# A change to a kernel

A Trainium2 kernel in Tile. Each change is traced through the code before it is run; then its result is given, and at the end why.

## The inputs

From the reference program:

~~~python
D_MODEL = 1024
BATCH = 1
SEQ = 2048
DEPTH = 1
CHUNK = 64
Q_BLOCK = 128
EPS = 1e-6
D_MIX = D_MODEL
M_HEADS = 4
M_WIDTH = D_MIX // 2
M_HEAD_DIM = M_WIDTH // M_HEADS
CONV_WIDTH = 4
A_HEADS = 4
A_WIDTH = D_MIX - M_WIDTH
A_HEAD_DIM = A_WIDTH // A_HEADS
A_QK_DIM = A_HEAD_DIM // 2
IN_SIZES = (2 * M_WIDTH, M_WIDTH, M_WIDTH, M_HEADS, M_HEADS, A_WIDTH, A_WIDTH, A_WIDTH)
IN_COLS = sum(IN_SIZES)
IN_SPLITS = tuple(int(s) for s in np.cumsum(IN_SIZES)[:-1])
N_GROUPS = 4
EXPERTS_PER_GROUP = 8
N_EXPERTS = N_GROUPS * EXPERTS_PER_GROUP
TOP_K = 2
D_EXPERT = D_MODEL // 2
MOE_BLOCK = 256
kernel_name = 'hymba_mlstm_diffattn_hmoe_block'
_drawn_inputs = setup_inputs
def setup_inputs(seed: int = 0) -> dict:
    key = jax.random.key(seed)
    ks = jax.random.split(key, 24)
    nrm = jax.random.normal
    f32 = jnp.float32
    L = DEPTH
    gain = lambda k, n: 1.0 + 0.01 * nrm(k, (L, n), f32)
    return {
        'x': nrm(ks[0], (BATCH, SEQ, D_MODEL), f32),
        'norm1_w': gain(ks[1], D_MODEL),
        'w_in': nrm(ks[2], (L, D_MODEL, IN_COLS), f32) * D_MODEL ** -0.5,
        'b_igate': 0.1 * nrm(ks[3], (L, M_HEADS), f32),
        'b_fgate': jnp.linspace(3.0, 6.0, M_HEADS, dtype=f32)[None, :] + 0.1 * nrm(ks[4], (L, M_HEADS), f32),
        'conv_w': nrm(ks[5], (L, CONV_WIDTH, 2 * M_WIDTH), f32) * CONV_WIDTH ** -0.5,
        'conv_b': 0.01 * nrm(ks[6], (L, 2 * M_WIDTH), f32),
        'm_norm_w': gain(ks[7], M_HEAD_DIM),
        'q_norm_w': gain(ks[8], A_QK_DIM),
        'k_norm_w': gain(ks[9], A_QK_DIM),
        'lambda_q1': 0.1 * nrm(ks[10], (L, A_QK_DIM), f32),
        'lambda_k1': 0.1 * nrm(ks[11], (L, A_QK_DIM), f32),
        'lambda_q2': 0.1 * nrm(ks[12], (L, A_QK_DIM), f32),
        'lambda_k2': 0.1 * nrm(ks[13], (L, A_QK_DIM), f32),
        'a_norm_w': gain(ks[14], A_HEAD_DIM),
        'w_out': nrm(ks[15], (L, D_MIX, D_MODEL), f32) * D_MIX ** -0.5,
        'norm2_w': gain(ks[16], D_MODEL),
        'w_group': nrm(ks[17], (L, D_MODEL, N_GROUPS), f32) * D_MODEL ** -0.5,
        'b_group': 0.01 * nrm(ks[18], (L, N_GROUPS), f32),
        'w_expert': nrm(ks[19], (L, D_MODEL, N_EXPERTS), f32) * D_MODEL ** -0.5,
        'b_expert': 0.01 * nrm(ks[20], (L, N_EXPERTS), f32),
        'w_gate': nrm(ks[21], (L, N_EXPERTS, D_MODEL, D_EXPERT), f32) * D_MODEL ** -0.5,
        'w_up': nrm(ks[22], (L, N_EXPERTS, D_MODEL, D_EXPERT), f32) * D_MODEL ** -0.5,
        'w_down': nrm(ks[23], (L, N_EXPERTS, D_EXPERT, D_MODEL), f32) * D_EXPERT ** -0.5,
    }
def setup_inputs(seed=0):
    import zlib
    import numpy as np
    out = dict(_drawn_inputs(seed))
    spreads = {}
    factors = {'b_igate': 64.0,
     'conv_b': 4.506,
     'm_norm_w': 3.869,
     'q_norm_w': 5.106,
     'k_norm_w': 4.231,
     'lambda_q1': 5.857,
     'a_norm_w': 4.498,
     'norm2_w': 3.208,
     'b_group': 5.835,
     'b_expert': 4.807}
    for name, (base, spread) in spreads.items():
        noise = np.random.default_rng([zlib.crc32(name.encode()), seed]).standard_normal(out[name].shape)
        drawn = base * np.exp(spread * noise) if base else spread * noise
        out[name] = __import__('jax').numpy.asarray(drawn.astype(out[name].dtype))
    for name, factor in factors.items():
        out[name] = (out[name] * factor).astype(out[name].dtype)
    return out
~~~

## The kernel

This version passes the check below. Parts that the changes do not touch are left out, as marked.

~~~python
import math
import concourse.bass as bass
import concourse.tile as tile
from concourse import mybir
from concourse.bass import ds
F32 = mybir.dt.float32
F32R = mybir.dt.float32r
BF16 = mybir.dt.bfloat16
I32 = mybir.dt.int32
U32 = mybir.dt.uint32
AF = mybir.ActivationFunctionType
OP = mybir.AluOpType
# ... lines 13 to 16 left out
P = 128
NB = S // P
DC = D // P
H = 4
# ... lines 21 to 53 left out
M, Q = P // 2, P // 4
NEG = -1e30
def block_kernel(tc, a, out):
# ... lines 57 to 91 left out
    with tc.tile_pool(name="const", bufs=1) as cp, tc.tile_pool(name="dram", bufs=1, space=DRAM) as dp:
# ... lines 93 to 200 left out
        with tc.tile_pool(name="wa", bufs=1) as wap, tc.tile_pool(name="sa", bufs=2) as sx, \
                tc.tile_pool(name="pa", bufs=1, space=PSUM) as pp:
# ... lines 203 to 313 left out
        for j in range(2, 4):
            H4.append(wp.tile([P, 2048], F32R, name=f"H{j}"))
            L4.append(wp.tile([P, 2048], F32R, name=f"L{j}"))
# ... lines 317 to 320 left out
        sp = rr.__enter__()
# ... lines 322 to 674 left out
        for g in range(NS):
# ... lines 676 to 678 left out
            if g + 1 < NS:
# ... lines 680 to 682 left out
                if g % 2 == 0:
                    todo += spread(vo, *VO0, PR[4])
                    todo.append((0.46, 4, 9, lambda: load_hs(U + 2)))
                    if U + 1 < 32:
                        todo += spread(qk_atoms(U + 1, 0), *QK0, PR[4])
                else:
# ... lines 689 to 691 left out
                    todo.append((0.6, 4, 10, lambda: load_qt(U + 2)))
            todo += spread(pv_atoms(g), *PV, PR[2])
            todo += spread(ml_atoms(g), *ML, PR[3])
            if g % 2 == 0 and g > 0:
                todo.append((NRM, 5, 0, lambda: norms(U - 1)))
            if g % 4 == 0:
                todo.append((0.01, 6, 0, lambda: load_kv(g // 4 + 1)))
            if 5 <= i < 9:
                todo.append((LW[0], 7, 0, lambda: load_w(r + 1, i - 5)))
            if 6 <= i < 10:
                todo.append((LW[1], 7, 1, lambda: split_w(r + 1, i - 6)))
            if r == H - 1:
                if i in (10, 11):
                    todo.append((0.5, 7, 0, lambda: load_w(H, i - 6)))
                if i == 14:
                    todo.append((0.26, 7, 0, first_cat))
                if i == 15:
                    for part in (4, 5):
                        todo.append((FC[0], 7, 0, lambda part=part: split_w(H, part)))
                        todo.append((FC[0], 7, 1, lambda part=part: load_w(H, part + 2)))
# ... lines 712 to 731 left out
        def load(slot, j, wg, wu, wd, queue=nc.sync):
# ... lines 733 to 766 left out
        with tc.tile_pool(name="oo", bufs=2, reuse_waits="tile") as sp, \
                tc.tile_pool(name="po", bufs=1, space=PSUM, reuse_waits="tile") as pp:
# ... lines 769 to 816 left out
            before = sp.tile([P, P], BF16, name="before", bufs=1)
# ... lines 818 to 933 left out
                at = sp.tile([P, NE], F32, name="at")
# ... lines 935 to 977 left out
                    if i + 1 < NB and d in (4, 6):
                        turn_block(i + 1, d // 2 - 2)
                if i < NB - 1:
                    finish_block(i, py)
            i = NB - 1
            finish_half(i, py, 0)
            for d in range(DC):
                part(d, 1)
                if d == 0:
                    route_b(i - 1)
                if d == 4:
                    turn_x2(i, 0)
                if d == 6:
                    logits(i, 0, 4)
            finish_half(i, py, 1)
            turn_x2(i, 1)
            logits(i, 4, DC)
            route_a(i)
            normed(i)
            route_b(i)
            t3 = sp.tile([NE, 3, NE], F32, name="t3", bufs=1)
            V.scalar_tensor_tensor(t3, cnt[:NE, None, :].to_broadcast([NE, 3, NE]), float(HEAVY), m3, op0=OP.is_gt, op1=OP.mult)
            oc = sp.tile([NE, 8], F32, name="oc", bufs=1)
            V.tensor_reduce(oc[:, 0:3], t3, axis=AX.X, op=OP.add)
            taken, total, mine, rest, ka, kb, key, rank = (oc[:, j:j + 1] for j in range(8))
            V.tensor_scalar(rest, total, -1.0, float(NE - FIXED), op0=OP.mult, op1=OP.add)
            V.tensor_scalar(kb, taken, pcol[:, 1:2], total, op0=OP.subtract, op1=OP.mult)
            V.tensor_scalar(ka, taken, LEAD, rest, op0=OP.add, op1=OP.mult)
            V.tensor_scalar(ka, ka, kb, mine, op0=OP.add, op1=OP.mult)
            V.tensor_scalar(key, ka, kb, pcol[:, 2:3], op0=OP.subtract, op1=OP.add)
            o1 = sp.tile([NE, NE], F32, name="o1", bufs=1)
            V.tensor_scalar(o1, ident[:NE, :NE], key, None, op0=OP.mult)
            kr = pp.tile([P, 2, NE], F32, name="prk")
            T.matmul(kr[:NE, 0, :], ones32, o1, start=True, stop=True)
            V.tensor_scalar(o1, kr[:NE, 0, :], key, None, op0=OP.is_lt)
            V.tensor_reduce(rank, o1, axis=AX.X, op=OP.add)
            V.tensor_scalar(o1, io32[:NE], rank, None, op0=OP.is_equal)
            V.tensor_tensor(t3[:, 0, :], cnt[:NE], m3[:, 2, :], OP.mult)
            V.tensor_reduce(ka, t3[:, 0, :], axis=AX.X, op=OP.add)
            kr = pp.tile([P, 2, NE], F32, name="prk")
            T.matmul(kr[:1, 0, :], pcol[:, 0:1], o1, start=True, stop=True)
            T.matmul(kr[:1, 1, :], ka, o1, start=True, stop=True)
            V.tensor_copy(cnti[:, :2 * NE].rearrange("o (k e) -> o k e", k=2), kr[:1])
            mc = sp.tile([1, 1], F32, name="mc")
            V.reduce_max(mc, cnt[0:1, :], axis=AX.X)
            V.tensor_copy(cnti[:, n_of:n_max], cnt[0:1, :])
            V.tensor_copy(cnti[:, n_max:], mc)
        keep.__exit__(None, None, None)
        sched = tc.manual_schedule()
        sched.__enter__()
        with tc.tile_pool(name="mo", bufs=2, reuse_waits="tile") as sp, \
                tc.tile_pool(name="pm", bufs=1, space=PSUM, reuse_waits="tile") as pp:
            R4 += [sp.tile([P, 2048], F32, name=f"R{j}", bufs=1) for j in range(EARLY, RAWS)]
            xg0 = sp.tile([P, D], F32, name="xg0", bufs=1)
            xg1 = sp.tile([P, D], F32, name="xg1", bufs=1)
            yE = sp.tile([P, D], F32, name="yE", bufs=1)
            for t in (xg0, xg1, yE):
                G.memset(t, 0.0)
            IX = {}
            def fetch_slots(i):
                if i < NE:
                    if i < FIXED:
                        eid[i] = i
                    else:
                        eid[i] = nc.values_load(cnti[:1, ids_at + i:ids_at + i + 1], engines=(mybir.EngineType.SP, mybir.EngineType.Activation)[:2 if i < 3 else 1], min_val=0,
                                                max_val=NE - 1, skip_runtime_bounds_check_because="a place's expert")
                    IX[i] = sp.tile([P, 2, 4], F32, name="ix2", bufs=AHEAD + 5)
                    e = eid[i]
                    nc.sync.dma_start(IX[i], tb_d[ds(e * SLOTS, 2 * P), :].rearrange("(k p) c -> p k c", p=P))
            def gather(ix, xg):
                G.indirect_dma_start(out=xg, out_offset=None, in_=h2_d,
                                     in_offset=bass.IndirectOffsetOnAxis(ap=ix[:, 0:1].bitcast(I32), axis=0),
                                     bounds_check=S - 1, oob_is_err=False)
            def new_xT():
                return sp.tile([P, 2, DC, P], F32R, name="xT")
            def turn(xT, xg, hfs=(0, 1)):
                for hf in hfs:
                    pt = pp.tile([P, 4, P], F32, name="pt", bufs=2)
                    for j in range(4):
                        T.transpose(pt[:, j, :], xg[:, (hf * 4 + j) * P:(hf * 4 + j + 1) * P], ident)
# ... lines 1058 to 1065 stand in the diff
                return th
            def new_pgu():
                return [pp.tile([P, 512], F32, name="pgu", bufs=2) for _ in range(2)]
            def new_py():
                return [pp.tile([P, 512], F32, name=f"py{n}", bufs=1) for n in range(2)]
            def new_hT():
                return sp.tile([P, 2, 4, P], F32R, name="hT", bufs=1)
            def ffn1(pgu, xT, d, w):
                wh, wl = (t.rearrange("p (m n) -> p m n", m=2) for t in w)
                for c in range(2):
                    n = slice(c * 256, (c + 1) * 256)
                    for m, (l, r) in enumerate(((0, wh), (0, wl), (1, wh))):
                        T.matmul(pgu[c], xT[:, l, d, :], r[:, :, n], start=d == 0 and m == 0, stop=d == DC - 1 and m == 2)
            def turn_h(th, hT, c):
                pt = pp.tile([P, 4, P], F32, name="pt", bufs=2)
                for j in range(2):
                    T.transpose(pt[:, j, :], th[:, j * P:(j + 1) * P], ident)
                b = slice(c * 2, c * 2 + 2)
                split_h(hT[:, 0, b, :], pt[:, 0:2, :])
                split_l(hT[:, 1, b, :], pt[:, 0:2, :], hT[:, 0, b, :])
            def ffn2(py, hT, f, w):
                wh, wl = w
                for n in range(2):
                    c = slice(n * 512, (n + 1) * 512)
                    for m, (l, r) in enumerate(((0, wh), (0, wl), (1, wh))):
                        T.matmul(py[n], hT[:, l, f, :], r[:, c], start=f == 0 and m == 0, stop=f == 3 and m == 2)
            def emit(py, ix):
                y = sp.tile([P, D], F32, name="y")
                for n in range(2):
                    A.activation(y[:, n * 512:(n + 1) * 512], py[n], AF.Copy, scale=ix[:, 1:2])
                scatter(y, ix)
            def scatter(y, ix):
                G.indirect_dma_start(out=out, out_offset=bass.IndirectOffsetOnAxis(ap=ix[:, 2:3].bitcast(I32), axis=0),
                                     in_=y, in_offset=None, compute_op=OP.add)
            def few_turn_x(m, r0):
                xH = sp.tile([P, DC, M], F32, name="xH", bufs=1)
                for hf in range(2):
                    pt = pp.tile([P, 4, P], F32, name="pt", bufs=2)
                    for j in range(4):
                        T.transpose(pt[:, j, :m], xg1[r0:r0 + m, (hf * 4 + j) * P:(hf * 4 + j + 1) * P],
# ... lines 1106 to 1112 stand in the diff
                    for q in range(P // m):
# ... lines 1114 to 1120 stand in the diff
                A.activation(hH[:, c, :], pt[:, 0, :], AF.Copy)
            def few_ffn2(hH, e, m):
                px = pp.tile([P, 512], F32, name="px", bufs=2)
                n, w = P // m, D * m // P
                for f in range(4):
                    raw = R4[(6 * e + 4 + f // 2) % RAWS][:, f % 2 * 1024:(f % 2 + 1) * 1024]
                    for q in range(n):
# ... lines 1128 to 1140 stand in the diff
                    A.activation(yE[r0:r0 + m, q * w:(q + 1) * w], px[q * m:(q + 1) * m, :w], AF.Copy)
                G.tensor_scalar(yE[r0:r0 + m], yE[r0:r0 + m], IX[e][r0:r0 + m, 1, 1:2], None, op0=OP.mult)
            def few_return(e, m):
                scatter(yE[:m], IX[e][:m, 1])
            engines = [mybir.EngineType.PE, mybir.EngineType.DVE, mybir.EngineType.Activation, mybir.EngineType.Pool]
            why = "counts of 2048 tokens"
            for i in range(AHEAD):
                fetch_slots(i)
            gather(IX[0][:, 0], xg1)
            gather(IX[1][:, 0], xg0)
            for u in range(LOOK):
                ready(u)
            xT = new_xT()
            turn(xT, xg1)
            for t in range(EARLY, RAWS):
                load_next(t, nc.scalar)
            py, hT, th, waiting = None, None, None, None
            for e in range(NE + 1):
                u = first_half(e)
                fetch_slots(e + AHEAD)
                if e < NE:
                    n = nc.values_load(cnti[:1, n_at + e:n_at + e + 1], min_val=0, max_val=S, skip_runtime_bounds_check_because=why)
                    gather(IX[e][:, 1], xg1)
                    xTn = new_xT() if e + 1 < NE else None
                    pgu = new_pgu()
                    for d in range(DC):
                        ffn1(pgu, xT, d, parts((u + d) // 2, d % 2))
                        ready(u + d + LOOK)
                        if d < 2 and e:
                            if d == 0:
                                hT = new_hT()
                            turn_h(th[d], hT, d)
                        if d == 2 and waiting:
                            emit(*waiting)
                        if d in (3, 5) and xTn is not None:
                            turn(xTn, xg0, (d // 4,))
                            if d == 5 and e + 2 < NE:
# ... lines 1178 to 1184 stand in the diff
                    emit(*waiting)
                    hT = new_hT()
                    for d in range(2):
                        turn_h(th[d], hT, d)
                    thn = None
                if e:
                    py = new_py()
                def down(f):
                    if e:
# ... lines 1194 to 1237 stand in the diff
                    xT, th = xTn, thn
            emit(*waiting)
            sched.__exit__(None, None, None)
            n = nc.values_load(cnti[:1, n_max:], min_val=0, max_val=S, skip_runtime_bounds_check_because=why)
            with tc.If(n > 2 * P):
                with tc.For_i(0, NE, 1) as e:
                    ne = nc.values_load(cnti[:1, ds(n_of + e, 1)], min_val=0, max_val=S, skip_runtime_bounds_check_because=why)
                    with tc.If(ne > 2 * P):
                        with tc.For_i(2 * P, ne, P) as s0:
                            ix = sp.tile([P, 4], F32, name="ix")
                            nc.sync.dma_start(ix, tb_d[ds(e * SLOTS + s0, P), :])
                            gather(ix, xg0)
                            w = [a[k][0, ds(e, 1)].rearrange("o k n -> (o k) n") for k in ("w_gate", "w_up", "w_down")]
                            for j in range(6):
                                load(j, j, *w)
                            hT, py, pgu = new_hT(), new_py(), new_pgu()
                            xT = new_xT()
                            turn(xT, xg0)
                            for d in range(DC):
                                split(d // 2, d // 2, d % 2)
                                ffn1(pgu, xT, d, parts(d // 2, d % 2))
                            for c in range(2):
                                turn_h(hidden(pgu[c], 256), hT, c)
                            for f in range(4):
                                split(4 + f // 2, f // 2, f % 2)
                                ffn2(py, hT, f, parts(f // 2, f % 2))
                            emit(py, ix)
        ring_b.__exit__(None, None, None)
        ring_c.__exit__(None, None, None)
        ring_a.__exit__(None, None, None)
_INS = ["x", "norm1_w", "w_in", "b_igate", "b_fgate", "conv_w", "conv_b", "m_norm_w", "q_norm_w", "k_norm_w",
        "lambda_q1", "lambda_k1", "lambda_q2", "lambda_k2", "a_norm_w", "w_out", "norm2_w", "w_group", "b_group",
        "w_expert", "b_expert", "w_gate", "w_up", "w_down"]
def kernel(**inputs):
    import numpy as np
    import concourse.bacc as bacc
    from concourse.bass_utils import run_bass_kernel_spmd
    nc = bacc.Bacc("TRN2", target_bir_lowering=False, num_devices=1)
    arrays, aps = {}, {}
    for name in _INS:
        arr = np.ascontiguousarray(inputs[name])
        arrays[name] = arr
        aps[name] = nc.dram_tensor(name, arr.shape, mybir.dt.from_np(arr.dtype), kind="ExternalInput").ap()
    out = nc.dram_tensor("out", (OROWS, D), F32, kind="ExternalOutput").ap()
    with tile.TileContext(nc) as tc:
        block_kernel(tc, aps, out)
    r = run_bass_kernel_spmd(nc, [arrays], core_ids=[0])
    return r.results[0]["out"][:S].reshape(1, S, D)
~~~

## The check

Each version is built for the chip and then run in the instruction-level simulator with its race detector on. The run must end, and the outputs must be finite and agree with the reference within bounds. A version can fail by a data race, a semaphore race, a deadlock, NaN or inf, wrong values, a read of memory that it has not written, or a refusal by the build. The simulator fills memory that was never written with NaN and refuses most reads of bytes that still belong to an earlier tile. Tile gives a tile its slot at its first write; tiles of one tag take their slots in the order in which the code first writes them, while other ready work may be reordered; a deadlock over slots is found when the kernel is built. The race detector takes semaphore waits and drains, with what follows from them, as order. Queue order serves between TensorE's matmuls and transposes, except in the row-tile case below; on another engine it does not order a compute instruction's write after an earlier compute instruction's read, whatever the distance. It also counts as data races, when nothing orders them, two engines on one PSUM bank and 32-partition quadrant, reads included; two matmuls from different row tiles of one tiling mode into one bank and quadrant; and two Pool instructions in which different Q7 cores both read or both write the same 16 partitions, the cores being counted from each operand's start partition. A wait on an engine's compute instruction covers its earlier compute instructions. Most reads of SBUF or PSUM bytes last written under another tensor's name are refused, padding included.

## Change 1, to the kernel above

~~~diff
--- before.py
+++ after.py
@@ -1058,8 +1058,8 @@
                     h = slice(hf * 4, hf * 4 + 4)
                     split_h(xT[:, 0, h, :], pt)
                     split_l(xT[:, 1, h, :], pt, xT[:, 0, h, :])
-            def hidden(pgu, n, tag=None):
-                th = sp.tile([P, n], F32, name=f"th{n}", tag=tag or f"th{n}", bufs=1 if tag else 2)
+            def hidden(pgu, n):
+                th = sp.tile([P, n], F32, name=f"th{n}", tag=f"th{n}")
                 A.activation(th, pgu[:, :n], AF.Tanh, scale=0.5)
                 V.scalar_tensor_tensor(th, th, 1.0, pgu[:, :n], op0=OP.add, op1=OP.mult)
                 V.tensor_tensor(th, pgu[:, n:2 * n], th, OP.mult)
@@ -1106,7 +1106,7 @@
                                     ident[r0:r0 + m, r0:r0 + m])
                     A.activation(xH[:, hf * 4:hf * 4 + 4, :m], pt[:, :, :m], AF.Copy)
                 return xH
-            def few_ffn1(xH, e, m, c, tag=None):
+            def few_ffn1(xH, e, m, c):
                 px = pp.tile([P, 512], F32, name="px", bufs=2)
                 for d in range(DC):
                     w = R4[(6 * e + d // 2) % RAWS][:, d % 2 * 1024:(d % 2 + 1) * 1024].rearrange("p (m n) -> p m n", m=2)
@@ -1114,7 +1114,7 @@
                         h = c * 2 + q
                         T.matmul(px[q * m:(q + 1) * m, :2 * P], xH[:, d, :m], w[:, :, h * P:(h + 1) * P],
                                  start=d == 0, stop=d == DC - 1, skip_group_check=True)
-                return hidden(px, P, tag)
+                return hidden(px, P)
             def few_turn_h(th, hH, c):
                 pt = pp.tile([P, 4, P], F32, name="pt", bufs=2)
                 T.transpose(pt[:, 0, :], th, ident)
@@ -1128,13 +1128,13 @@
                         T.matmul(px[q * m:(q + 1) * m, :w], hH[:, f // n, f % n * m:(f % n + 1) * m],
                                  raw[:, q * w:(q + 1) * w], start=f == 0, stop=f == 3, skip_group_check=True)
                 return px
-            def few_up(e, m, xH, tag=None):
-                return [few_ffn1(xH, e, m, c, tag) for c in range(m // Q)]
-            def few_down(e, m, th):
+            def few_up(e, m, xH):
+                return [few_ffn1(xH, e, m, c) for c in range(m // Q)]
+            def few_turn(th):
                 hH = sp.tile([P, 2, P], F32, name="hH", bufs=1)
                 for c, t in enumerate(th):
                     few_turn_h(t, hH, c)
-                return few_ffn2(hH, e, m)
+                return hH
             def few_emit(e, m, r0, px):
                 w = D * m // P
                 for q in range(P // m):
@@ -1178,7 +1178,7 @@
                                 gather(IX[e + 2][:, 0], xg0)
                         if d in (3, 5) and e:
                             done(e - 1, 4 + d // 4)
-                        if d == 4:
+                        if d == 3:
                             tc.mark_branch_hint_location(f"more{e}", n > P, engines)
                     thn = [hidden(p, 256) for p in pgu]
                 else:
@@ -1194,44 +1194,54 @@
                         v = first_half(e) + (8 if e < NE else 0) + f
                         ffn2(py, hT, f, parts(v // 2, v % 2))
                         ready(v + LOOK)
-                down(0)
-                down(1)
                 if e < NE:
                     with tc.If(n > P, label=f"more{e}", preferred_fallthrough_block=True) as more:
-                        tc.mark_branch_hint_location(f"more{e}b", n > P + Q, engines)
+                        tc.mark_branch_hint_location(f"more{e}b", n <= P + Q, engines)
                         xH = few_turn_x(Q, 0)
-                        down(2)
-                        ta = few_up(e, Q, xH, "thA")
-                        with tc.If(n > P + Q, label=f"more{e}b", preferred_fallthrough_block=True) as many:
-                            tc.mark_branch_hint_location(f"more{e}c", n > P + M, engines)
+                        down(0)
+                        ta = few_up(e, Q, xH)
+                        with tc.If(n <= P + Q, label=f"more{e}b", preferred_fallthrough_block=False) as single:
+                            down(1)
+                            hH = few_turn(ta)
+                            down(2)
+                            few_emit(e, Q, 0, few_ffn2(hH, e, Q))
+                            down(3)
+                            few_return(e, Q)
+                        with single.Else():
+                            tc.mark_branch_hint_location(f"more{e}c", n <= P + M, engines)
                             xH = few_turn_x(Q, Q)
-                            pa = few_down(e, Q, ta)
+                            down(1)
+                            hH = few_turn(ta)
                             tb = few_up(e, Q, xH)
-                            few_emit(e, Q, 0, pa)
-                            down(3)
-                            pb = few_down(e, Q, tb)
-                            with tc.If(n > P + M, label=f"more{e}c", preferred_fallthrough_block=True) as most:
+                            pa = few_ffn2(hH, e, Q)
+                            down(2)
+                            with tc.If(n <= P + M, label=f"more{e}c", preferred_fallthrough_block=False) as double:
+                                few_emit(e, Q, 0, pa)
+                                hH = few_turn(tb)
+                                down(3)
+                                few_emit(e, Q, Q, few_ffn2(hH, e, Q))
+                                few_return(e, M)
+                            with double.Else():
                                 xH = few_turn_x(M, M)
+                                few_emit(e, Q, 0, pa)
+                                hH = few_turn(tb)
+                                td = [few_ffn1(xH, e, M, 0)]
+                                pb = few_ffn2(hH, e, Q)
                                 few_emit(e, Q, Q, pb)
-                                few_emit(e, M, M, few_down(e, M, few_up(e, M, xH)))
+                                td.append(few_ffn1(xH, e, M, 1))
+                                down(3)
+                                few_emit(e, M, M, few_ffn2(few_turn(td), e, M))
                                 few_return(e, P)
-                            with most.Else():
-                                few_emit(e, Q, Q, pb)
-                                few_return(e, M)
-                        with many.Else():
-                            down(3)
-                            few_emit(e, Q, 0, few_down(e, Q, ta))
-                            few_return(e, Q)
                         for j in range(4):
                             done(e, j)
                     with more.Else():
-                        down(2)
-                        down(3)
+                        for f in range(4):
+                            down(f)
                         for j in range(4):
                             done(e, j)
                 else:
-                    down(2)
-                    down(3)
+                    for f in range(4):
+                        down(f)
                 if e:
                     waiting = (py, IX[e - 1][:, 0])
                 if e < NE:
~~~

### Trace

1. The hunks, in order.
 - `hidden` loses `tag`; every caller now uses tag `th{n}` with the pool's `bufs=2`. The `thA` tag disappears.
 - `few_ffn1` and `few_up` lose `tag`.
 - `few_down` becomes `few_turn` (fills `hH`) plus an explicit `few_ffn2`.
 - The hint for `more{e}` moves from d == 4 to d == 3.
 - The branch tree is rewritten. `down(0)` and `down(1)` move inside `more` and `more.Else`. The inner tests become `n <= P + Q` and `n <= P + M` with `preferred_fallthrough_block=False`. Orders of `px`, `hH`, `xH`, `th128`, `yE` and `py` change.

2. Coverage of `down(f)`, each path by hand.
 - n <= 128: `for f in range(4)` gives 0,1,2,3.
 - n <= 160: `down(0)` in `more`, then 1,2,3 in `single`.
 - n <= 192: 0; 1 and 2 in `single.Else`; 3 in `double`.
 - n > 192: 0; 1, 2; 3 after `td.append`.
 - e == NE: 0 to 3 in the last else.
 Each path runs f=0 first and f=3 last, so the `start=f == 0` and `stop=f == 3` flags land correctly. For e=0, `if e` makes every call empty.

3. Row coverage. n in 129..160 computes rows 0:32 and returns `few_return(e, Q)`. n in 161..192 emits rows 0:32 and 32:64 and returns M = 64. n above 192 adds `few_emit(e, M, M, ...)` and returns 128. The inverted tests match their hint expressions, and each `Else` directly follows its If. The slices match the old ones, so no row is lost or returned twice.

4. `th128`, two slots. Could `ta`, `tb` and the two `td` tiles collide? `ta` takes one and `tb` the other. `few_turn(ta)` stands before `few_up` for `tb`, so `ta` is dead once its transpose runs. In `double.Else`, `hH = few_turn(tb)` precedes `td = [few_ffn1(xH, e, M, 0)]`. Hence td[0] can take `ta`'s slot and td[1] `tb`'s. If a tile read in both branches is held until the later branch, `single` and `double` still ask for no `th128` tile, and the Else branches hold the last reader. No cycle. `th256` had two buffers before through `bufs=1 if tag else 2`, so it stays at two.

5. `hH`, one slot. In `single.Else` the first `hH` (of `ta`) is last read by `pa = few_ffn2(hH, e, Q)`, ahead of both `few_turn(tb)` calls. In `double.Else` the second is read by `pb = few_ffn2(hH, e, Q)` before `few_turn(td)`. With m = Q, n = 4, so `f // n` is 0 and only `hH[:, 0, :]` is read, which c = 0 wrote. With m = M, n = 2 reads c = 0 and 1, and td has two members. No unwritten half is read.

6. `px`, two banks, longest path: ta's px is free after `hidden`; tb's px likewise; `pa` stays live through `down(2)` and into both inner branches. In `double`, `few_emit(e, Q, 0, pa)` comes first, and even if `pa` is held for the Else, tb's bank serves the next `few_ffn2`. In `double.Else`, `pa` is emitted, td[0]'s px is used and freed by `hidden`, `pb` is written and emitted, then td[1]'s px and the final px. At most two are live at once. In the printed pool, pt 2 + px 2 + pgu 2 + py 2 makes eight banks, unchanged.

7. `xH`, one slot. The Q,0 tile is read by `ta`'s matmuls before `few_turn_x(Q, Q)`; that one by `tb`'s before `few_turn_x(M, M)`. Both `td` calls use the M tile. The transposes sit on row groups 0, 32 and 64:128. Each call goes through both `pt` banks, and the next occupant waits for the ScalarE copy out, so two row tiles do not write one bank unordered.

8. `yE` and `IX`. `few_emit` writes rows on ScalarE, then Pool scales them in place with all operands at the same start partition, then Pool's DMA scatters. Emit still precedes return in each branch. Core shares are unchanged. In the deepest path `few_emit(e, Q, 0, pa)` now follows `few_turn_x(M, M)`, which touches only `xg1`, `ident`, `pt` and `xH`.

9. `ready(v + LOOK)` now runs for f = 0,1 inside branches as well. Its body is left out. `done(e - 1, 4 + d // 4)` at d = 3 frees the raw tile with down halves 8 and 9, so by then `ready(u + d + LOOK)` has to have reached half 9, suggesting LOOK of at least 6. Calls with f = 0,1 then prepare gate/up halves of the next expert, the same kind that f = 2,3 prepared in both branches before. Every path makes the four calls in order. Nothing printed breaks here.

10. `py` is the sharpest point. `py = new_py()` is only a call; the first write used to be `down(0)` outside the If and is now `down(0)` inside `more`, with a sibling first write in `more.Else`. `py0` and `py1` have one bank each. The old occupant is read by `emit(*waiting)` at d == 2 on ScalarE. In `more.Else`, does the first matmul wait for that read? The PE's intervening work (ffn1 of d = 3..7, `turn` at d 3 and 5) does not visibly force it. The reuse wait has to be carried by the tile into both branches. Tile generates the waits by tile history; how it carries a reuse wait into a sibling branch is not in the printed lines. No printed line shows it dropped. The slot demand itself closes, since `emit` precedes the If and no other `py` is live.

11. Reads of `py` after the join: `waiting = (py, IX[e - 1][:, 0])` is emitted at the next expert's d == 2, after all branches. Those reads followed branch-local `down(3)` writes before too. Both siblings write the same tile object under one name, so no stale name is read.

12. Hint at d == 3: `n` is loaded before the d loop, so the condition exists. `more{e}b` and `more{e}c` are marked ahead of their Ifs, inside the enclosing block. `preferred_fallthrough_block=False` is a layout preference; its effect on the build cannot be read here.

13. Weighing: coverage, slot order and row ranges all close. The riskiest new access is the first `py` matmul in `more.Else` against `emit`'s ScalarE read. It rests on the tile-carried reuse wait for the `py` slot. A race there is the main alternative, possible but not shown. The forecast is a pass.

Verdict before the run: it passes the check (chance of passing: 72 in 100).

### Result

The version deadlocked.

~~~text
DeadlockException: Deadlock detected!
Tile th128_18578 (needed by I-18504, BassTileConditionalBlock from kernel.py::1218) is waiting for a slot of tag 'th128' (without tag= or offset=, a tile's tag is its name) of pool 'mo' (bufs=2); all of that tag's slots are held by th128_18387, th128_18483.
If the tiles on a line above must be live at the same time, raise bufs= for their tag or give some of them another tag.
  line 1292, in kernel: with tile.TileContext(nc) as tc:
~~~

## Why change 1 failed

Another version passed the same check. Against the failing version:

~~~diff
--- before.py
+++ after.py
@@ -1059,7 +1059,7 @@
                     split_h(xT[:, 0, h, :], pt)
                     split_l(xT[:, 1, h, :], pt, xT[:, 0, h, :])
             def hidden(pgu, n):
-                th = sp.tile([P, n], F32, name=f"th{n}", tag=f"th{n}")
+                th = sp.tile([P, n], F32, name=f"th{n}", tag=f"th{n}", bufs=3 if n == P else 2)
                 A.activation(th, pgu[:, :n], AF.Tanh, scale=0.5)
                 V.scalar_tensor_tensor(th, th, 1.0, pgu[:, :n], op0=OP.add, op1=OP.mult)
                 V.tensor_tensor(th, pgu[:, n:2 * n], th, OP.mult)
@@ -1196,42 +1196,34 @@
                         ready(v + LOOK)
                 if e < NE:
                     with tc.If(n > P, label=f"more{e}", preferred_fallthrough_block=True) as more:
-                        tc.mark_branch_hint_location(f"more{e}b", n <= P + Q, engines)
+                        tc.mark_branch_hint_location(f"more{e}b", n > P + Q, engines)
                         xH = few_turn_x(Q, 0)
                         down(0)
                         ta = few_up(e, Q, xH)
-                        with tc.If(n <= P + Q, label=f"more{e}b", preferred_fallthrough_block=False) as single:
+                        with tc.If(n > P + Q, label=f"more{e}b", preferred_fallthrough_block=True) as many:
+                            tc.mark_branch_hint_location(f"more{e}c", n > P + M, engines)
+                            xH = few_turn_x(Q, Q)
+                            down(1)
+                            hH = few_turn(ta)
+                            tb = few_up(e, Q, xH)
+                            few_emit(e, Q, 0, few_ffn2(hH, e, Q))
+                            down(2)
+                            hH = few_turn(tb)
+                            down(3)
+                            few_emit(e, Q, Q, few_ffn2(hH, e, Q))
+                            with tc.If(n > P + M, label=f"more{e}c", preferred_fallthrough_block=True) as most:
+                                xH = few_turn_x(M, M)
+                                few_emit(e, M, M, few_ffn2(few_turn(few_up(e, M, xH)), e, M))
+                                few_return(e, P)
+                            with most.Else():
+                                few_return(e, M)
+                        with many.Else():
                             down(1)
                             hH = few_turn(ta)
                             down(2)
                             few_emit(e, Q, 0, few_ffn2(hH, e, Q))
                             down(3)
                             few_return(e, Q)
-                        with single.Else():
-                            tc.mark_branch_hint_location(f"more{e}c", n <= P + M, engines)
-                            xH = few_turn_x(Q, Q)
-                            down(1)
-                            hH = few_turn(ta)
-                            tb = few_up(e, Q, xH)
-                            pa = few_ffn2(hH, e, Q)
-                            down(2)
-                            with tc.If(n <= P + M, label=f"more{e}c", preferred_fallthrough_block=False) as double:
-                                few_emit(e, Q, 0, pa)
-                                hH = few_turn(tb)
-                                down(3)
-                                few_emit(e, Q, Q, few_ffn2(hH, e, Q))
-                                few_return(e, M)
-                            with double.Else():
-                                xH = few_turn_x(M, M)
-                                few_emit(e, Q, 0, pa)
-                                hH = few_turn(tb)
-                                td = [few_ffn1(xH, e, M, 0)]
-                                pb = few_ffn2(hH, e, Q)
-                                few_emit(e, Q, Q, pb)
-                                td.append(few_ffn1(xH, e, M, 1))
-                                down(3)
-                                few_emit(e, M, M, few_ffn2(few_turn(td), e, M))
-                                few_return(e, P)
                         for j in range(4):
                             done(e, j)
                     with more.Else():
~~~

The message reports three claims on the two slots of tag `th128`. `ta` is first written before `with tc.If(n <= P + Q, ...) as single:` and read inside both of its branches. Tile schedules an If as one unit, so a tile from outside that is read within stays held until the whole If ends. `few_turn(ta)` standing early in `single.Else` therefore frees nothing.

`tb` is written in `single.Else` and read by `few_turn(tb)` inside the `double` If, so it too is held across that block. `td = [few_ffn1(xH, e, M, 0)]` inside the block needs a third slot. The ids fit: the holders th128_18387 and th128_18483 are likely `ta` and `tb`, and th128_18578, wanted by block I-18504, is likely `td[0]`.

The rule rests on the message, which names a conditional block as the one waiting, and on Tile's unit scheduling of an If.

The repair cures it in two parts. `few_turn(tb)` moves ahead of the inner If, and `bufs=3 if n == P else 2` leaves room for `ta` plus two tiles of `few_up(e, M, xH)`. By count, bufs=3 alone would fall short, because the old tree needs four: `ta`, `tb` and both `td` (not run).

The original kernel kept `ta` under tag `thA` and read `tb` before its inner If.

On a chip. The build stops while the instructions are being ordered, so no program exists and nothing reaches a chip.

The trace in hindsight. Step 4 went wrong. It says "`ta` is dead once its transpose runs" and "td[0] can take `ta`'s slot and td[1] `tb`'s". It then raised the right doubt, a tile "held until the later branch", and closed it by looking only for `th128` tiles in `single` and `double`. The demand lies in `double.Else`.

Counting the tiles read across each If would have shown it: `ta` over the outer one, `tb` over the inner one, plus `td` inside, against `bufs=2`. Step 1 had noted that the `thA` tag disappears, but no step asked what it had protected.

Step 6 did allow `pa` to be held across the inner If. Its count holds, since the inner `px` tiles can use the other slot one after another. Step 13 ranked a `py` race as the main alternative. The passing version has the same first write of `py` in both branches of `more`, and no race was reported. Step 13 inherits the false close of step 4.

To carry over. When a change merges tags or moves a tile's reader into a Tile If, count every tile written before that If and read inside it as held until the whole If ends. Add the tiles of the same tag that must be live together inside: a sum above `bufs` cannot fit.
